# A change to a kernel

A Trainium2 kernel in Tile. Each change is traced through the code before it is run; then its result is given, and at the end why.

## The inputs

From the reference program:

~~~python
D_MODEL = 1024
BATCH = 1
SEQ = 1024
DEPTH = 1
GDN_HEAD_K = 128
GDN_HEAD_V = 128
GDN_HEADS = D_MODEL // GDN_HEAD_V
GDN_CONV = 4
GDN_CHUNK = 64
GDN_QK_DIM = GDN_HEADS * GDN_HEAD_K
GDN_V_DIM = GDN_HEADS * GDN_HEAD_V
GDN_CONV_DIM = 2 * GDN_QK_DIM + GDN_V_DIM
ATT_HEAD_DIM = 128
ATT_HEADS = D_MODEL // ATT_HEAD_DIM
ATT_KV_HEADS = 2
ATT_Q_DIM = ATT_HEADS * ATT_HEAD_DIM
ATT_KV_DIM = ATT_KV_HEADS * ATT_HEAD_DIM
IDX_HEADS = 8
IDX_DIM = 64
TOPK_MAX = 256
Q_BLOCK = 128
ROPE_THETA = 500000.0
ROPE_FRACTION = 4
D_FF = 4 * D_MODEL
EPS = 1e-6
IN_SPLITS = (GDN_CONV_DIM, GDN_V_DIM, GDN_HEADS, GDN_HEADS,
             ATT_Q_DIM, ATT_KV_DIM, ATT_KV_DIM,
             IDX_HEADS * IDX_DIM, IDX_DIM, IDX_HEADS,
             D_MODEL, D_MODEL)
IN_PROJ_DIM = (GDN_CONV_DIM + GDN_V_DIM + 2 * GDN_HEADS + ATT_Q_DIM + 2 * ATT_KV_DIM
               + IDX_HEADS * IDX_DIM + IDX_DIM + IDX_HEADS + 2 * D_MODEL)
kernel_name = "hybrid_gdn_dsa_gated_merge"
def setup_inputs(seed: int = 0) -> dict:
    key = jax.random.key(seed)
    ks = jax.random.split(key, 14)
    f32 = jnp.float32
    def gain(k, n):
        return 1.0 + 0.02 * jax.random.normal(k, (DEPTH, n), f32)
    x = jax.random.normal(ks[0], (BATCH, SEQ, D_MODEL), f32)
    norm_mix_g = gain(ks[1], D_MODEL)
    w_in = jax.random.normal(ks[2], (DEPTH, D_MODEL, IN_PROJ_DIM), f32) * D_MODEL ** -0.5
    conv_w = jax.random.normal(ks[3], (DEPTH, GDN_CONV, GDN_CONV_DIM), f32) * GDN_CONV ** -0.5
    a_log = jnp.log(jax.random.uniform(ks[4], (DEPTH, GDN_HEADS), f32, 1.0, 16.0))
    dt = jnp.exp(jax.random.uniform(ks[5], (DEPTH, GDN_HEADS), f32, math.log(1e-3), math.log(1e-1)))
    dt_bias = dt + jnp.log(-jnp.expm1(-dt))
    gdn_norm_g = gain(ks[6], GDN_HEAD_V)
    q_norm_g = gain(ks[7], ATT_HEAD_DIM)
    k_norm_g = gain(ks[8], ATT_HEAD_DIM)
    w_out = jax.random.normal(ks[9], (DEPTH, D_MODEL, D_MODEL), f32) * D_MODEL ** -0.5
    norm_mlp_g = gain(ks[10], D_MODEL)
    w_mlp_up = jax.random.normal(ks[11], (DEPTH, D_MODEL, D_FF), f32) * D_MODEL ** -0.5
    w_mlp_down = jax.random.normal(ks[12], (DEPTH, D_FF, D_MODEL), f32) * D_FF ** -0.5
    return {"x": x, "norm_mix_g": norm_mix_g, "w_in": w_in, "conv_w": conv_w,
            "a_log": a_log, "dt_bias": dt_bias, "gdn_norm_g": gdn_norm_g,
            "q_norm_g": q_norm_g, "k_norm_g": k_norm_g, "w_out": w_out,
            "norm_mlp_g": norm_mlp_g, "w_mlp_up": w_mlp_up, "w_mlp_down": w_mlp_down}
def setup_inputs(seed=0):
    import zlib
    import numpy as np
    out = dict(_drawn_inputs(seed))
    spreads = {}
    factors = {'norm_mix_g': 3.883,
     'gdn_norm_g': 8.0,
     'q_norm_g': 8.0,
     'k_norm_g': 8.0,
     'norm_mlp_g': 11.997}
    for name, (base, spread) in spreads.items():
        noise = np.random.default_rng([zlib.crc32(name.encode()), seed]).standard_normal(out[name].shape)
        drawn = base * np.exp(spread * noise) if base else spread * noise
        out[name] = __import__('jax').numpy.asarray(drawn.astype(out[name].dtype))
    for name, factor in factors.items():
        out[name] = (out[name] * factor).astype(out[name].dtype)
    return out
~~~

## The kernel

This version passes the check below. Parts that the changes do not touch are left out, as marked.

~~~python
import math
from contextlib import ExitStack
import numpy as np
import concourse.bass as bass
import concourse.tile as tile
from concourse import mybir
F32 = mybir.dt.float32
F32R = mybir.dt.float32r
BF16 = mybir.dt.bfloat16
F16 = mybir.dt.float16
I32 = mybir.dt.int32
AF = mybir.ActivationFunctionType
OP = mybir.AluOpType
# ... lines 14 to 16 left out
P = 128
S = 1024
D = 1024
NB = S // P
# ... lines 21 to 28 left out
LOW = -1.0e38
# ... lines 30 to 43 left out
def body(tc, a, out, dbg=None):
    nc = tc.nc
    ctx = ExitStack()
    V, A, G, PE, SY = nc.vector, nc.scalar, nc.gpsimd, nc.tensor, nc.sync
    def pool(name, bufs=1, side=None, space=None):
        kw = {}
        if space is not None:
            kw["space"] = space
        elif side is not None:
            kw["side"] = side
        if space is not DRAM:
            kw["reuse_waits"] = "tile"
        es = ExitStack()
        p = es.enter_context(tc.tile_pool(name=name, bufs=bufs, **kw))
        return p, es
    def dump(name, ap):
        if dbg and name in dbg:
            SY.dma_start(dbg[name], ap)
    w_in = a["w_in"][0]
    w_out = a["w_out"][0]
    w_up = a["w_mlp_up"][0]
    w_down = a["w_mlp_down"][0]
    x = a["x"][0]
    out = out[0]
    padl, padl_es = pool("padl", side="left")
    ones32 = padl.tile([P, 32], F32, name="padl")
    G.memset(ones32, 1.0)
    cst, cst_es = pool("cst", side="left")
    dr, dr_es = pool("dr", space=DRAM)
    htp, ht_es = pool("htp", side="left")
    mkp, mk_es = pool("mkp", side="left")
    scp, sc_es = pool("scp", side="left")
    w8, w8_es = pool("w8", side="right")
    ix, ix_es = pool("ix", side="right")
    pd, pd_es = pool("pd", bufs=2, space=PSUM)
    p1, p1_es = pool("p1", bufs=2, space=PSUM)
    ps_, ps_es = pool("ps_", bufs=2, space=PSUM)
    def slot(i, shape, dt):
        return w8.tile(shape, dt, name=f"w{i}")
    wv = Weave(tc)
    V_, A_, G_, PE_, SY_ = (wv.engine(e, n) for e, n in ((V, "V"), (A, "A"), (G, "G"), (PE, "PE"), (SY, "SY")))
    def rsq_w(pl, dst, src, n, tag, apart=True):
        t = pl.tile([P, max(n, 4)], F32, name=tag + "t")[:, :n]
        V_.tensor_scalar(dst.bitcast(I32), src.bitcast(I32), -0.5, float(0x5F3759DF), op0=OP.mult, op1=OP.add)
        for _ in range(3):
            if apart:
                yield
            V_.scalar_tensor_tensor(t, dst, -0.5, src, op0=OP.mult, op1=OP.mult)
            if apart:
                yield
            V_.tensor_tensor(t, t, dst, op=OP.mult)
            if apart:
                yield
            V_.scalar_tensor_tensor(dst, t, 1.5, dst, op0=OP.add, op1=OP.mult)
# ... lines 98 to 133 left out
    def load(u):
        if u == 0:
            raws[u] = ix.tile([P, KT, P], F32, name="iq", bufs=2)
            G_.memset(raws[u][:, :, 88:], 0.0)
# ... lines 138 to 141 left out
    def loads():
        G_.memset(ones, 1.0)
        for sign in (1, -1):
            G_.affine_select(ident, ident if sign < 0 else ones, pattern=[[-sign, P]], compare_op=OP.is_ge, fill=0.0,
# ... lines 146 to 207 left out
    def turn_raw():
# ... lines 209 to 224 left out
        yield ("rk", 1)
# ... lines 226 to 231 left out
    def raw_out(k, ps):
# ... lines 233 to 238 left out
        wv.done("rk", k)
    def norm1(half):
        bs = slice(half * 4, half * 4 + 4)
        for tb in (4, 6, 7, 5) if half else range(4):
# ... lines 243 to 247 left out
            if tb in (3, 5):
                junk = ix.tile([P, S], F32, name="ikl")
                V_.tensor_tensor_reduce(out=junk, in0=xs[tb], in1=xs[tb], op0=OP.mult, op1=OP.add, scale=1.0,
                                        scalar=0.0, accum_out=nss[:, tb:tb + 1])
                continue
            junk = scp.tile([P, S], BF16, name="tkeq")
            A_.activation(junk, xs[tb], AF.Square, accum_out=nss[:, tb:tb + 1])
# ... lines 255 to 258 left out
        yield from rsq_w(cst, nr[:, bs], nms[:, bs], 4, "n2", apart=False)
# ... lines 260 to 271 left out
        wv.t = t
# ... lines 273 to 291 left out
    def weights(us):
        for u in us:
# ... lines 294 to 309 left out
            for js in ((0, 1),) if u == 1 else [(j,) for j in range(KT // kn)]:
# ... lines 311 to 318 left out
                for j in js:
                    hi, lo, src = sp[j]
                    eng, nm = (G_, "G") if 0 else (V_, "V")
# ... lines 322 to 388 left out
    def dense():
        jobs = [(0, 0), (1, 0), (0, 1), (1, 1), (1, 2)]
        jobs += [(2, t) for t in range(3)] + [(3, 0)] + [(u, t) for u in (5, 6) for t in range(4)]
        for u, t2 in jobs:
            if u in WIDE:
                yield from wide_dense()
                continue
            nm = units[u][0]
            if u == 0 and t2 == 0:
# ... lines 398 to 401 left out
                for k in range(KT):
                    yield ("rk", k)
# ... lines 404 to 477 left out
    def misc_post():
# ... lines 479 to 493 left out
        yield from rope(ix, ikv, ropeI, NB, 0, 1, 8, "ri", V_)
# ... lines 495 to 545 left out
        PE_.matmul(pg[:, 1, :64], ones, c64(gl_), start=True, stop=True)
        yield
        V_.tensor_copy(c64(gc), pg[:, 0, :64])
        V_.tensor_copy(c64(gx).rearrange("p (h b) -> p b h", h=H), pg[:, 0, :64].rearrange("p (b h) -> p b h", h=H))
        V_.tensor_scalar(c64(ngc), pg[:, 0, :64], -1.0, None, op0=OP.mult)
        A_.activation(c64(egl), pg[:, 1, :64], AF.Exp)
        yield
        V_.tensor_tensor(c64(egd), pg[:, 1, :64], c64(gc), op=OP.subtract)
        A_.activation(eg, gc, AF.Exp)
        yield
        A_.activation(egd, egd, AF.Exp)
        pg = p1.tile([P, 4, P], F32, name="tp")
        PE_.transpose(pg[:64, 0, :], c64(gx), ident)
        yield
        gr = ix.tile([64, P], F32, name="gt")
# ... lines 561 to 567 stand in the diff
    def iq_turn(u, q):
        for p in range(3):
            if u or p:
                yield ("iqw", u - (p == 0), (p - 1) % 3)
            qs = ix.tile([P, 2, 4, P], F32R, name="iqs", bufs=1)
            s_ = slice(2 * p, 2 * p + 2)
            A_.activation(qs[:, :, :, 0:64], q[:, s_], AF.Copy)
            yield
            V_.tensor_tensor(qs[:, :, :, 64:128], q[:, s_], qs[:, :, :, 0:64].bitcast(F32), op=OP.subtract)
            yield
            f = qs.bitcast(F32).rearrange("p b h k -> p (b h k)")
            t = ix.tile([P, S], F32, name="iqn")
            for half in range(2):
                hs = slice(half * HALF, (half + 1) * HALF)
                yield "V"
# ... lines 583 to 598 left out
    def iq_post(u, out):
        q = out.rearrange("p b (h d) -> p b h d", h=4)
        yield ("pout", u + 1, 2)
        yield from rope(ix, q, ropeI, 6, 2, 4, 8, "rq", V_)
# ... lines 603 to 607 left out
        def flush(n):
            while len(pend) > n:
                qb, hd, rl, n_ = pend.pop(0)
                sc = iw[:, qb, hd:hd + 1]
                if hd == 0:
                    V_.tensor_scalar(scores[qb], rl[:, :n_], sc, None, op0=OP.mult)
                else:
                    V_.scalar_tensor_tensor(scores[qb], rl[:, :n_], sc, scores[qb], op0=OP.mult, op1=OP.add)
                if hd == 7:
                    G_.affine_select(scores[qb][:, n_ - P:], scores[qb][:, n_ - P:], pattern=[[-1, P]],
                                     compare_op=OP.is_ge, fill=LOW, base=0, channel_multiplier=1)
                    wv.done("scores", qb)
        for qb in range(2, NB):
# ... lines 621 to 640 left out
    def proj_post(ready, key, nm, t, b0, nb, nh):
# ... lines 642 to 646 left out
        if nm != "av":
# ... lines 648 to 651 left out
            for b in range(nb):
                yield "A"
                for hh in range(nh):
                    junk = ix.tile([P, P], BF16, name="hj")
                    A_.activation(junk, v[:, b, hh, :], AF.Square, accum_out=ss[:, b, hh:hh + 1])
# ... lines 657 to 662 left out
            yield from rsq_w(ix, rf, sf, 16, "hr")
            yield
            V_.tensor_tensor(g, g, rf[:, :, None].to_broadcast([P, 16, P]), op=OP.mult)
            yield
            G_.tensor_tensor(g, g, gain[:, None, :].to_broadcast([P, 16, P]), op=OP.mult)
            yield from rope(ix, v, ropeA, nb, b0, nh, 16, "ra", G_)
        yield
        SY_.dma_start(dst, t)
        wv.done("put", *key)
        yield
        wv.done("stored", *key)
    MK = dr.tile([NB, P, S], BF16, name="MK")
    masks = {qb: scores[qb].bitcast(BF16)[:, :(qb + 1) * P] for qb in range(2, NB)}
    thr = scp.tile([P, 6], F32, name="thr")
    cand = scp.tile([P, 6], F32, name="cand")
    cnt = scp.tile([P, 6], F32, name="cnt")
    tmp = scp.tile([P, 6], I32, name="tki")
    def search(cs, acts):
# ... lines 681 to 693 stand in the diff
                                     op0=OP.is_ge, op1=OP.add, accum_out=cnt[:, qb - 2:qb - 1])
                lim, ok, fail = float(TOPK), OP.is_ge, OP.is_lt
            else:
                for qb in acts:
                    yield "A"
                    junk = scp.tile([P, S], F16, name="tkcm")
                    A_.activation(junk, full[qb], AF.Sign, scale=-1.0, bias=cand[:, qb - 2:qb - 1],
                                  accum_out=cnt[:, qb - 2:qb - 1])
                lim, ok, fail = float(S - 2 * TOPK), OP.is_le, OP.is_gt
            yield
            ci, ti = cand[:, cs].bitcast(I32), tmp[:, cs]
            if bit == 31:
                V_.tensor_scalar(thr[:, cs].bitcast(I32), cnt[:, cs], lim, -1.0, op0=ok, op1=OP.add)
                V_.tensor_scalar(ci, thr[:, cs].bitcast(I32), 1 << 30, None, op0=OP.bitwise_xor)
            else:
# ... lines 709 to 715 left out
        if first_:
            wv.done("search", 0)
            return
        for qb in acts:
            wv.add(8, above(qb))
    def above(act):
        cs = slice(act - 2, act - 1)
        nxt = scp.tile([P, 2], F32, name="nxt", bufs=2)
# ... lines 724 to 727 left out
        V_.tensor_scalar(junk[:, :n], scores[act], thr[:, cs], None, op0=OP.is_gt, op1=OP.add, accum_out=cnt[:, cs])
        for p_, c0 in enumerate((0, HALF)):
            yield "V"
            c1 = min(n, c0 + HALF)
            big = scp.tile([P, HALF], F32, name="tkcm")
            V_.tensor_scalar(big[:, :c1 - c0], scores[act][:, c0:c1], thr[:, cs], BIG, op0=OP.is_le, op1=OP.mult)
            V_.tensor_tensor_reduce(out=big[:, :c1 - c0], in0=scores[act][:, c0:c1], in1=big[:, :c1 - c0],
                                    op0=OP.add, op1=OP.min, scale=1.0, scalar=BIG, accum_out=nxt[:, p_:p_ + 1])
        yield
        V_.tensor_tensor(nxt[:, 0:1], nxt[:, 0:1], nxt[:, 1:2], op=OP.min)
        tm, ti, ni = tmp[:, cs], thr[:, cs].bitcast(I32), nxt[:, 0:1].bitcast(I32)
        V_.tensor_scalar(tm, cnt[:, cs], float(TOPK), -1.0, op0=OP.is_ge, op1=OP.mult)
        yield
        V_.tensor_tensor(ni, ni, ti, op=OP.bitwise_xor)
        yield
        V_.tensor_tensor(ni, ni, tm, op=OP.bitwise_and)
        yield
        V_.tensor_tensor(ti, ti, ni, op=OP.bitwise_xor)
        yield
# ... lines 747 to 752 stand in the diff
        for qb in range(2, NB):
            yield "V"
            junk = scp.tile([P, S], F16, name="tkeq")
            V_.tensor_scalar(junk[:, :(qb + 1) * P], scores[qb], thr[:, qb - 2:qb - 1], None,
                             op0=OP.is_gt, op1=OP.add, accum_out=cnt[:, qb - 2:qb - 1])
        yield
        V_.tensor_scalar(need, cnt, -1.0, float(TOPK), op0=OP.mult, op1=OP.add)
        for qb in range(2, NB):
            n = (qb + 1) * P
            th = thr[:, qb - 2:qb - 1]
            eq = scp.tile([P, S], F16, name="tkeq")
            cum = scp.tile([P, S], F16, name="tkcm")
            yield "V"
            V_.tensor_scalar(eq[:, :n], scores[qb], th, None, op0=OP.is_equal)
            yield "V"
# ... lines 768 to 777 left out
        for qb in range(2):
            m = scp.tile([P, 2, P], BF16, name="tkcm")
            G_.memset(m[:, 0, :], 0.0)
            G_.affine_select(m[:, 1, :], m[:, 0, :], pattern=[[-1, P]], compare_op=OP.is_ge, fill=NEG, base=0,
                             channel_multiplier=1)
            yield
            SY_.dma_start(MK[qb, :, :(qb + 1) * P], m[:, 1 - qb:, :])
        wv.done("masks")
    wv.add(0, loads())
    wv.add(0, gain())
    wv.add(0, weights(range(1, 2)))
    wv.add(2, vectors())
    wv.add(9, warm())
    for half in range(2):
        wv.add(half, norm1(half))
    wv.add(0, turn_raw())
    wv.add(1, weights(range(1)))
    wv.add(1, weights(range(2, 3)))
# ... lines 796 to 802 stand in the diff
    SG = [dr.tile([4, P, S], F32, name=f"SG_{g}") for g in range(2)]
    ZA = [dr.tile([NB, 4, 32, 32], F32, name=f"ZA{h}") for h in range(H)]
    ZU = [dr.tile([NB * 4, 8, 4, 32], F32, name=f"ZU{h}") for h in range(H)]
    TO = [dr.tile([S, P], F32, name=f"TO{h}") for h in range(H - 1)]
    TD = {(h, c): dr.tile([S, P], F32, name=f"TD{c}{h}") for h in range(H) for c in "kqv"}
    blk = lambda t, b: t[:, b * P:(b + 1) * P]
    st = [dict() for _ in range(H)]
    gunits = [(0, "k"), (0, "q"), (0, "v"), (1, "k")]
    for h in range(H):
        gunits += [(g, c) for g, c in ((h + 1, "q"), (h + 2, "k"), (h, "z"), (h + 1, "v"), (h, "a")) if g < H]
        if h == 0:
            gunits += [(g, "b") for g in range(EARLY)]
    gunits += [(h, "b") for h in range(EARLY, H)]
    ctile = {"q": 0, "k": 8, "v": 16}
    cstart = {"q": 0, "k": C_GK, "v": C_GV, "z": C_GZ, "a": C_GATEA, "b": C_GATEB}
# ... lines 818 to 869 left out
    def gate(u):
# ... lines 871 to 875 left out
        for half in range(2):
            hs = slice(half * HALF, (half + 1) * HALF)
# ... lines 878 to 892 left out
    def conv(u):
        h, c = gunits[u]
        ct = ctile[c] + h
        yield ("gp",)
# ... lines 897 to 900 left out
        G_.memset(cu[:, 0:3], 0.0)
# ... lines 902 to 915 left out
        o = (gq if c == "v" else gp).tile([P, S], F32, name={"k": "kt", "q": "qt", "v": "t4"}[c],
# ... lines 917 to 934 left out
    def by_tokens(h, c, o, t, u):
        for half in range(2):
            hs = slice(half * HALF, (half + 1) * HALF)
# ... lines 938 to 952 left out
    def keys(h):
# ... lines 954 to 958 left out
        es = gp.tile([P, NB, P], F32, name="es", bufs=3)
        am = gq.tile([P, NB, P], F32, name="am", bufs=2)
        um = slot(3, [P, NB, P], F32) if h % 3 == 2 else gp.tile([P, NB, P], F32, name="um", bufs=2)
# ... lines 962 to 970 left out
            if b % 4 == 3:
                A_.activation(es[:, b - 3:b + 1, :], es[:, b - 3:b + 1, :], AF.Exp, scale=-1.0)
        yield
        for half in range(2):
            hs = slice(half * 4, half * 4 + 4)
            yield tt.ready
            ps, slot_ = tt.get()
            for i in range(4):
                b = half * 4 + i
                PE_.matmul(ps[:, i, :], blk(kt, b), blk(kt, b), start=True, stop=True)
            yield
            V_.tensor_tensor(am[:, hs, :], ps, es[:, hs, :], op=OP.mult)
            tt.free(slot_)
        rk = gp.tile([P, NB], F32, name="rk", bufs=2)
        ke = gp.tile([P, NB], F32, name="ke", bufs=2)
        yield ("kss", h)
        V_.tensor_scalar(ke, st[h]["kss"], 4 * EPS, None, op0=OP.add)
        yield
        yield from rsq_w(gp, rk, ke, NB, "rk")
        ck = gp.tile([P, NB], F32, name="ck", bufs=2)
        av = gp.tile([P, NB], F32, name="av", bufs=3)
        nb_ = gp.tile([P, NB], F32, name="nb", bufs=3)
        yield
        V_.tensor_tensor(av, rk, beta[:, :, h], op=OP.mult)
        yield
        V_.tensor_tensor(ck, rk, av, op=OP.mult)
        V_.tensor_scalar(av, av, 0.5, None, op0=OP.mult)
        yield
        V_.scalar_tensor_tensor(nb_, ck, -1.0, eg[:, :, h], op0=OP.mult, op1=OP.mult)
        V_.tensor_tensor(am, am, ck[:, :, None].to_broadcast([P, NB, P]), op=OP.mult)
        for half in range(2):
            hs = slice(half * 4, half * 4 + 4)
            G_.affine_select(es[:, hs, :], es[:, hs, :], pattern=[[0, 4], [1, P]], compare_op=OP.is_ge,
                             fill=0.0, base=0, channel_multiplier=-1)
        yield
        st[h].update(aq=es, am=am, av=av, nb=nb_, um=um)
# ... lines 1007 to 1020 left out
        for j in range(31):
            w, m = j // 4 + 1, 31 - j
            G_.tensor_tensor(stmp[:, :w, :m], sx[:, :w, j:j + 1].to_broadcast([P, w, m]),
                             sa[:, j + 1:, j][:, None, :].to_broadcast([P, w, m]), op=OP.mult)
            G_.tensor_tensor(sx[:, :w, j + 1:], sx[:, :w, j + 1:], stmp[:, :w, :m], op=OP.subtract)
# ... lines 1026 to 1028 left out
        G_.memset(um, 0.0)
# ... lines 1030 to 1036 left out
    def squares(h, c):
# ... lines 1038 to 1043 left out
        t, slot_ = ot.get()
# ... lines 1045 to 1047 left out
        ss = st[h][c + "ss"] = gp.tile([P, NB], F32, name=c + "ss", bufs=2 if c == "k" else 3)
        for b in range(NB):
            A_.activation(blk(t, b), blk(t, b), AF.Square, accum_out=ss[:, b:b + 1])
# ... lines 1051 to 1054 left out
    def decayed(h):
# ... lines 1056 to 1058 left out
        kd = gp.tile([P, NB, P], F32, name="kd", bufs=2)
# ... lines 1060 to 1068 left out
    def turn_attention():
        yield ("scan", 0)
        todo = [("k", b) for b in range(0, NB, 2)] + [(g, qb) for qb in (0, 7, 1, 6, 2, 3, 5, 4) for g in range(2)]
        for w, b in todo:
            yield ot.ready
            t, slot_ = ot.get()
# ... lines 1075 to 1090 left out
    def join(h):
# ... lines 1092 to 1102 left out
        for b in range(NB):
            for p_ in range(2):
                lo_, hi_, c_ = slice(64 * p_, 64 * p_ + 32), slice(64 * p_ + 32, 64 * p_ + 64), 64 * p_ + 32 * (b % 2)
# ... lines 1106 to 1108 left out
        for p_ in range(2):
            for e in range(2):
                lo_, c_ = slice(64 * p_, 64 * p_ + 32), 64 * p_ + 32 * e
# ... lines 1112 to 1114 left out
        for b in range(NB):
            for p_ in range(2):
                lo_ = slice(64 * p_, 64 * p_ + 32)
# ... lines 1118 to 1123 left out
        for p_ in range(2):
            lo_, hi_ = slice(64 * p_, 64 * p_ + 32), slice(64 * p_ + 32, 64 * p_ + 64)
# ... lines 1126 to 1149 left out
    def queries(h):
# ... lines 1151 to 1155 left out
        for half in range(2):
            hs = slice(half * 4, half * 4 + 4)
            yield tt.ready
            ps, slot_ = tt.get()
# ... lines 1160 to 1167 left out
    def values(h):
# ... lines 1169 to 1171 left out
        vv = gp.tile([P, NB, P], F32, name="vv", bufs=2)
# ... lines 1173 to 1183 left out
    def scan(h):
# ... lines 1185 to 1192 left out
        oss = gp.tile([P, NB], F32, name="oss", bufs=2)
        d["oss"] = oss
        sta = None
        for b in range(NB):
            p_o = po.tile([P, 2, P], F32, name="oo")
            if b:
# ... lines 1199 to 1202 left out
                r = gp.tile([P, P], F32, name="sr", bufs=1)
                V_.scalar_tensor_tensor(r, p_ks, nb_[:, b:b + 1], vv[:, b, :], op0=OP.mult, op1=OP.add)
                qs = gp.tile([P, P], F32, name="sqs", bufs=1)
# ... lines 1206 to 1212 left out
            vn = gp.tile([P, P], F32, name="svn", bufs=2)
# ... lines 1214 to 1220 left out
            if b < NB - 1:
                sn = gp.tile([P, P], F32, name="sst", bufs=2)
# ... lines 1223 to 1230 left out
                V_.tensor_copy(oo[:, b, :], p_o[:, 1, :])
            yield
            junk = gp.tile([P, P], BF16, name="gj")
            A_.activation(junk, oo[:, b, :], AF.Square, accum_out=oss[:, b:b + 1])
        wv.done("scan", h)
        wv.add(4, output(h))
    def output(h):
        yield ("gate", (h, "a"))
        yield ("qss", h)
        if h:
            yield ("out", h - 1)
        oss, qss, oo, og = (st[h][k] for k in ("oss", "qss", "vv", "kt"))
        fo = gp.tile([P, NB], F32, name="fo", bufs=2)
        fe = gp.tile([P, NB], F32, name="fe", bufs=2)
        V_.tensor_scalar(fe, qss, 4 * EPS, 128 * EPS, op0=OP.add, op1=OP.mult)
        yield
        V_.scalar_tensor_tensor(fe, oss, 1.0 / P, fe, op0=OP.mult, op1=OP.add)
        yield
        yield from rsq_w(gp, fo, fe, NB, "fo")
        yield
        V_.tensor_tensor(oo, oo, fo[:, :, None].to_broadcast([P, NB, P]), op=OP.mult)
        yield
        if h < H - 1:
            of = oo.rearrange("p b c -> p (b c)")
            yield ot.ready
            og, slot_ = ot.get()
            for half in range(2):
                hs = slice(half * HALF, (half + 1) * HALF)
                yield "V"
                V_.transpose(og[:, hs], of[:, hs])
            yield
            dst = TO[h].rearrange("(y i) (r j) -> r i y j", i=32, r=4)
            for r in range(4):
                SY_.dma_start(dst[r], og[32 * r:32 * r + 32].rearrange("p (y j) -> p y j", j=32))
            yield
            ot.free(slot_)
            SY_.dma_start(oo, TO[h].rearrange("(b d) t -> d b t", d=P))
            after(("ol", h))
            yield ("ol", h)
            for half in range(2):
                hs = slice(half * HALF, (half + 1) * HALF)
                yield "V"
                V_.scalar_tensor_tensor(of[:, hs], of[:, hs], g025, zzs[h][:, hs], op0=OP.mult, op1=OP.mult)
            yield
            og = of
        else:
            for half in range(2):
                yield tt.ready
                ps, slot_ = tt.get()
                for i in range(4):
                    PE_.transpose(ps[:, i, :], oo[:, half * 4 + i, :], ident)
                yield
                hs = slice(half * HALF, (half + 1) * HALF)
                V_.scalar_tensor_tensor(og[:, hs], ps.rearrange("p a b -> p (a b)"), g025, zzs[h][:, hs],
                                        op0=OP.mult, op1=OP.mult)
                tt.free(slot_)
                yield
# ... lines 1288 to 1294 stand in the diff
    for u in (6, 5):
        wv.run(until=("put", u))
    ps_es.close()
    p1_es.close()
    ix_es.close()
    tp, tp_es = pool("tp", side="right")
    gp, gp_es = pool("gp", side="right")
    gq, gq_es = pool("gq", side="right")
    pt, pt_es = pool("pt", space=PSUM)
    tt = Ring(pt, [P, 4, P], "tt", 2)
    ot = Ring(gp, [P, S], "ot", 2)
# ... lines 1306 to 1312 stand in the diff
    wv.run(until=("at", 1, 4))
    for c in "kqv":
        wv.run(until=("turned", c, H - 1))
    for es in (gq_es, sc_es, mk_es):
        es.close()
    pB, pB_es = pool("pB", side="left")
    last = len(gunits) - 1
    kTh = [pB.tile([P, S], F32R, name=f"kTh{g}") for g in range(2)]
    kTl = [pB.tile([P, S], F32R, name=f"kTl{g}") for g in range(2)]
    vh = [pB.tile([P, NB, P], F32R, name="vh0"), None]
    vl = [pB.tile([P, NB, P], F32R, name="vl0"), None]
    ATT = [(qb, g) for qb in (0, 7, 1, 6, 2, 3, 5, 4) for g in range(2)]
    first = 1 - ATT[-1][0] // 4
    NA = len(ATT)
    xslot = (3, 1, 2, 5, 6, 7, 0, 4)
    x1, lds, woh, wol = {}, {}, {}, {}
    def kprep():
        yield ("out", H - 2)
        for g in range(2):
# ... lines 1332 to 1334 left out
            for half in range(2):
                hs = slice(half * HALF, (half + 1) * HALF)
# ... lines 1337 to 1341 left out
        yield from vprep(0)
    def vprep(g):
# ... lines 1344 to 1346 left out
        for half in range(2):
            bs = slice(half * 4, half * 4 + 4)
# ... lines 1349 to 1356 left out
        for idx, (qb, g) in enumerate(ATT):
# ... lines 1358 to 1371 left out
    def loadm():
        for idx, (qb, g) in enumerate(ATT):
# ... lines 1374 to 1377 left out
            ts = slice(qb * P, (qb + 1) * P)
# ... lines 1379 to 1391 left out
    def wout_weights():
        free = [("scan", 5), ("V", 1), ("w", last), ("out", H - 1), ("dense", last - 1), ("dense", last - 1)]
        stage = []
        for k in range(KT):
            yield free[k] if k < 6 else ("dense", last)
            stage.append(slot(xslot[k], [P, D], F32))
            SY_.dma_start(stage[k], w_out[k * P:(k + 1) * P, :])
        for k in range(KT):
            wo_ = halves(hpair(f"hh{k}")), halves(hpair(f"hl{k}"))
            for c in range(2):
                cs = slice(c * HALF, (c + 1) * HALF)
                woh[k, c], wol[k, c] = wo_[0][c], wo_[1][c]
                A_.activation(woh[k, c], stage[k][:, cs], AF.Copy)
                yield
                (V_, G_)[c].tensor_tensor(wol[k, c], stage[k][:, cs], woh[k, c].bitcast(F32), op=OP.subtract)
            wv.done("wosplit", k)
    def score():
        npr = 0
        for idx, (qb, g) in enumerate(ATT):
# ... lines 1411 to 1420 left out
            for i in range(4):
# ... lines 1422 to 1427 left out
                for c, (c0, c1) in enumerate(cuts):
                    yield ss.ready
                    s_, slot_ = ss.get()
# ... lines 1431 to 1437 left out
    def reduce(idx, i, c, slot_, s_, pi, mx, c0, c1, end):
        qb, g = ATT[idx]
# ... lines 1440 to 1442 left out
        V_.tensor_tensor_reduce(out=pi[:, c0:c1], in0=s_[:, :c1 - c0], in1=lds["m", qb][:, c0:c1], op0=OP.add,
                                op1=OP.min, scale=-P ** -0.5, scalar=mx[:, 0:1] if c else BIG, accum_out=mx[:, c:c + 1])
# ... lines 1445 to 1454 left out
        A_.activation(pi[:, :n], pi[:, :n], AF.Exp, scale=-1.0, bias=mx[:, c:c + 1], accum_out=nm[:, 1:2])
# ... lines 1456 to 1465 left out
    def values_out():
        for idx, (qb, g) in enumerate(ATT):
# ... lines 1468 to 1474 left out
            for kb in range(qb + 2):
                if kb <= qb:
                    yield ptr.ready
                    ps, slot_ = ptr.get()
# ... lines 1479 to 1504 left out
    def merge(idx, o_):
# ... lines 1506 to 1511 left out
        G_.tensor_tensor(t, t, m1, op=OP.add)
# ... lines 1513 to 1516 left out
        mh, ml = mm[:, 0], mm[:, 1]
        A_.activation(mh, t, AF.Copy)
        yield
        G_.tensor_tensor(ml, t, mh.bitcast(F32), op=OP.subtract)
        lds["mm", idx] = mh, ml
# ... lines 1522 to 1524 left out
    def wout():
        yield ("drained", last, 1)
        for idx, (qb, g) in enumerate(ATT):
            yield ("mm", idx)
            mh, ml = lds["mm", idx]
# ... lines 1530 to 1533 left out
            for j in range(4):
                k = 4 * g + j
                yield ("wosplit", k)
                for c in range(2):
                    for l, r in ((mh, woh), (mh, wol), (ml, woh)):
                        PE_.matmul(pw[c], l[:, j, :], r[k, c], start=k == 0 and l is mh and r is woh,
# ... lines 1540 to 1545 left out
    def residual(qb, pw):
        yield ("x", qb)
        yield 0.2
        for c in range(2):
            cs = slice(c * HALF, (c + 1) * HALF)
# ... lines 1551 to 1556 left out
        wv.t = t
        junk = tp.tile([P, D], BF16, name="th", bufs=2)
        A_.activation(junk, x1[qb], AF.Square, accum_out=nss[:, qb:qb + 1])
# ... lines 1560 to 1570 left out
    def roots(tbs, apart=False):
        for tb in tbs:
            yield ("ss", tb)
        bs = slice(tbs[0], tbs[-1] + 1, max(1, tbs[-1] - tbs[0]))
        V_.tensor_scalar(nms[:, bs], nss[:, bs], 1.0 / D, EPS, op0=OP.mult, op1=OP.add)
        yield from rsq_w(cst, nr[:, bs], nms[:, bs], len(tbs), "n2", apart=apart)
        yield
    def norms():
        qbs = [qb for qb, g in ATT if g]
        for n, grp in enumerate((qbs[0:2], qbs[2:4], qbs[4:6], qbs[6:7])):
            yield from roots(sorted(grp), apart=n < 2)
# ... lines 1582 to 1596 left out
    def norm2():
        for tb in range(first * 4, first * 4 + 4):
            yield ("scaled", tb)
        for c in range(2):
            ys = [x1[first * 4 + i][:, c * HALF:(c + 1) * HALF] for i in range(4)]
            for k in range(4 * c, 4 * c + 4):
                ring = (ss, ptr)[k % 2]
                yield ring.ready
                ps, slot_ = ring.get()
# ... lines 1606 to 1625 left out
    def early_columns():
# ... lines 1627 to 1630 left out
        for m in (0, 2):
# ... lines 1632 to 1637 left out
            for k in range(4):
# ... lines 1639 to 1644 left out
                ps, slot_ = ring.get()
# ... lines 1646 to 1650 left out
        for j in js:
            yield ("turned", 1)
            yield "V"
            t4 = part(first, 1)[j]
            V_.tensor_tensor(t4, t4, y22[j], op=OP.subtract)
        yield
        wv.done("early", 4)
    def early_rounded(m, k, ps, ring, slot_):
        cs = slice(min(EARLIER) % 4 * P, (max(EARLIER) % 4 + 1) * P)
        hi, lo = (t[:, cs] for t in comb[m, k])
        yield 0.2
        yield "A"
        A_.activation(hi, ps[:, cs], AF.Copy)
        yield
        yield "V"
# ... lines 1666 to 1672 stand in the diff
    wv.run(until=("V", 0))
    for es in (pj_es, po_es, pc_es, pt_es, gp_es):
        es.close()
    pM, pM_es = pool("pM", side="right")
    pA, pA_es = pool("pA", side="right")
    pS, pS_es = pool("pS", space=PSUM)
    ss = Ring(pS, [P, HALF], "s", 2)
    pT, pT_es = pool("pT", space=PSUM)
    ptr = Ring(pT, [P, HALF], "pt", 2)
    pO, pO_es = pool("pO", bufs=2, space=PSUM)
    vh[1] = pA.tile([P, NB, P], F32R, name="vh1")
    vl[1] = pA.tile([P, NB, P], F32R, name="vl1")
    wv.add(1, vprep(1))
    wv.add(4, score())
    wv.add(2, norms())
    wv.add(0, loadm())
    wv.add(0, loadx())
    wv.add(1, wout_weights())
    wv.add(3, values_out())
    wv.add(9, wout())
    wv.run(until=("scored",))
    wv.shared = True
    wv.run(until=("smax", NA - 1))
    pB_es.close()
    h2p, h2_es = pool("h2", side="left")
    mq, mq_es = pool("mq", side="left")
    for j in range(4):
        th, tl = (h2p.tile([P, 2, HALF], F32R, name=f"{n}{j}") for n in ("ha", "la"))
# ... lines 1701 to 1707 stand in the diff
    wv.add(2, early_columns())
    NP = FF // (2 * P)
    tok = lambda t: t ^ first
    mp = None
    def mslot(i, shape, dt=F32):
        return (mq if i < 3 else pM if i > 16 else mp).tile(shape, dt, name=f"m{i}")
    UP = ("p1", "p2", "p3", "p6", "p7", "p5", "p4")
    SEQ = [(q, p) for q in range(4) for p in UP[:2]]
    SEQ += [(q, p) for p in UP[2:5] for q in range(3)] + [(q, p) for q in range(3) for p in UP[5:]]
    SEQ += [(3, p) for p in UP[2:]] + [(q, p) for q in range(4, NP) for p in UP]
    NSEQ = len(SEQ)
    OS = (2, 10, 11, 12, 13)
    OR = len(OS)
    uraw, uop = {}, {}
    RS = lambda q: (8, 9) if q == 2 else ((6, 7) if q == 1 or q > 2 and q % 2 == 0 else (0, 1))
# ... lines 1723 to 1747 left out
    def up_sums(q, t):
# ... lines 1749 to 1756 left out
        for dst, x_, y, op, need, key in ((a21, a21, a22, OP.add, None, "s1"), (a11, a21, a11, OP.subtract, "p1", "s2"),
# ... lines 1758 to 1760 left out
            yield "G"
            G_.tensor_tensor(dst, x_, y, op=op)
# ... lines 1763 to 1788 left out
    def norm2b():
        tb = ATT[-1][0]
        i, r = tb % 4, nr[:, tb:tb + 1]
        yield from roots([tb])
# ... lines 1793 to 1814 left out
    def last_columns(m, i, row):
        yield ss.ready
        ps, slot_ = ss.get()
# ... lines 1818 to 1831 left out
    def columns(m, rows):
# ... lines 1833 to 1837 left out
        for k in range(4):
            ring = (ss, ptr)[k % 2]
            yield ring.ready
            ps, slot_ = ring.get()
# ... lines 1842 to 1885 left out
    def evacuated(i, q, p, ps):
# ... lines 1887 to 1921 left out
        for x_, o in {"p2": ((c11, (0, 0)),), "p5": ((u, (1, 0)), (w, (1, 1))), "p4": ((v, (0, 1)),)}.get(p, ()):
            wv.add(2, squared(q, x_, o))
    def squared(q, x_, o):
# ... lines 1925 to 1928 left out
        yield from stored_hidden(q, o)
# ... lines 1930 to 1940 left out
        at = {(0, 0): 1, (0, 1): 2, (1, 0): 0, (1, 1): 3}
# ... lines 1942 to 2018 left out
    def split(kind, m, src, name):
# ... lines 2020 to 2027 left out
        {"V": V_, "G": G_}[name].tensor_tensor(lo, src, hi.bitcast(F32), op=OP.subtract)
# ... lines 2029 to 2031 left out
    def hidden_ops():
        for m in range(len(UNITS)):
            yield ("a", m)
            yield from split("s", m, araw[m], "V")
            wv.done("aread", m)
    def down_ops():
        for m, (g, p, u) in enumerate(UNITS):
            k, c = ((0, 0), (1, 0), (0, 1), (1, 0), (0, 1), (0, 0), (1, 1))[p]
            yield ("b", g, k, c, u) if p in (0, 1, 6) else ("tsum", g, (3, 4, 1, 2)[p - 2], u)
            yield from split("t", m, braw[g, k, c, u], "V" if m % 2 or m + 4 >= len(UNITS) else "G")
# ... lines 2042 to 2058 left out
    def banks(n):
        return [pO.tile([P, HALF], F32, name="o") if i < 2 else pd.tile([P, HALF], F32, name="dd") for i in range(4)]             if n % 2 else [(ptr, ss)[i // 2].get()[0] for i in range(4)]
# ... lines 2061 to 2082 left out
    def down(g):
        U = GROUPS[g][1] // 2
        for i_, p in enumerate(ORDER[g]):
# ... lines 2086 to 2090 left out
            for tbs in ((0, 1), (2,), (3,)) if end else (range(4),):
                for u in range(U):
# ... lines 2093 to 2096 left out
                    for j in range(2):
                        for tb in tbs:
                            ts = slice(tb * P, (tb + 1) * P)
# ... lines 2100 to 2111 left out
    def added(n, tb, ps, g, p):
        yield 0.2
        ends = {5: (1, 1), 1: (0, 0), 3: (1, 0), 6: (0, 1)}.get(p) if g == NG - 1 else None
# ... lines 2115 to 2121 left out
                q = 4 * tok(t) + tb
                SY_.dma_start(out[q * P:(q + 1) * P, c * HALF:(c + 1) * HALF], xt)
        wv.done("bk", n, tb)
        if ends == (1, 1):
            turned(tb)
    def mlp():
        yield ("wout",)
        for n in range(NSEQ):
            yield from product(n)
        for g in range(NG):
            yield from down(g)
    ATT2 = [ATT[2 * j][0] for j in range(NB)]
    wv.add(0, up_loads())
    wv.add(1, up_ops())
    wv.add(9, mlp())
# ... lines 2137 to 2143 stand in the diff
    wv.add(2, basis())
    wv.add(0, x_loads())
    wv.add(1, a_loads())
    wv.add(1, hidden_ops())
    wv.add(0, down_loads())
    wv.add(5, down_ops())
    for g in range(NG):
        wv.add(4, down_sums(g))
# ... lines 2152 to 2172 stand in the diff
        self.chains.append([prio, len(self.chains), gen, self.now, None, self.now])
    def done(self, *key):
        self.ev[key] = self.now
    def issue(self, name, ins, dur, lat, port=False):
        prev = self.last.get(name)
        if prev is not None:
            self.tc.add_manual_dep(ins.ins, prev, mybir.DependencyInfo(
                mybir.DependencyClass.NoSync, mybir.DependencyReason.DATA), reason="order")
        self.last[name] = ins.ins.name
        start = max(self.busy.get(name, 0.0), self.now)
        if port and self.shared:
            self.port = [i for i in self.port if i[1] > self.now]
            for a, b in self.port:
                if start + dur <= a:
                    break
                start = max(start, b)
            self.port = sorted(self.port + [(start, start + dur)])
        end = start + dur
        self.busy[name] = end
        if name == "PE":
            self.now = end
        self.t = max(self.t, end + lat)
        return ins
    def transfer(self, name, ins):
        sides = [x[0].ap for x in (ins.ins.outs, ins.ins.ins)]
        n = math.prod(c for _, c in sides[0])
        run = max(1, min(ap[-1][1] if ap[-1][0] == 1 else 1 for ap in sides))
        work = n / run / 16 * (15 + 4 * run / 20.5) / 1e3
        begin = max(max(self.busy.get(name, 0.0), self.now) + 1.45, self.server)
        self.server = begin + 0.7 * work
        self.landed = begin + work
        start = max(self.busy.get(name, 0.0), self.now)
        return self.issue(name, ins, 0.42, max(0.0, self.landed - start - 0.42))
    def run(self, until=None):
        while self.chains and (until is None or until not in self.ev):
            best, soon = None, None
            for c in self.chains:
# ... lines 2210 to 2218 left out
                elif c[4] is not None:
                    free = self.busy.get(c[4], 0.0)
                    c[3] = max(c[3], free)
                    if not self.shared or free <= self.now + 1e-6:
# ... lines 2223 to 2244 left out
class Ring:
    def __init__(self, pool, shape, name, bufs):
        self.pool, self.shape, self.name, self.bufs, self.n, self.freed = pool, shape, name, bufs, 0, set()
    def ready(self):
        return self.n < self.bufs or self.n - self.bufs in self.freed
    def get(self):
        self.n += 1
        return self.pool.tile(self.shape, F32, name=self.name, bufs=self.bufs), self.n - 1
    def free(self, i):
        self.freed.add(i)
class _Ordered:
    def __init__(self, wv, eng, name):
        self.wv, self.eng, self.name = wv, eng, name
    def port(self, op, args, kw):
        if self.name == "G":
            return op != "memset"
        ins = [t for t in args[1:] if hasattr(t, "shape")] + [kw[k] for k in ("in0", "in1") if k in kw]
        if op in ("tensor_tensor", "scalar_tensor_tensor", "tensor_tensor_reduce"):
            return sum(t.space != PSUM for t in ins if t.shape[1:] != (1,)) > 1
        return op in ("tensor_scalar", "tensor_copy") and ins[0].space != PSUM and "accum_out" not in kw
# ... lines 2265 to 2271 stand in the diff
            n = 1
            for d in o.shape[1:]:
                n *= d
# ... lines 2275 to 2295 stand in the diff
    i = np.arange(P)
    c["c_triu"] = (i[:, None] <= i[None, :]).astype(np.float32)
    fa = [float.fromhex(s) for s in (
        "0x1.0p+0", "0x1.c2ef76p-2", "0x1.8d275ep-3", "0x1.5dc95ap-4", "0x1.341190p-5", "0x1.0f5386p-6",
        "0x1.ddee9cp-8", "0x1.a4ee40p-9", "0x1.72ba44p-10", "0x1.46831ap-11", "0x1.1f91f0p-12",
        "0x1.fa8b84p-14", "0x1.be2188p-15", "0x1.88ec22p-16", "0x1.5a0f4ep-17", "0x1.30c94ep-18")]
    def table(f):
        ang = np.arange(S, dtype=np.float32)[:, None] * np.array(f, np.float32)[None, :]
        cs, sn = np.cos(ang), np.sin(ang)
        t = np.stack([np.concatenate([cs, cs], 1), np.concatenate([-sn, sn], 1)]).astype(np.float32)
        return np.ascontiguousarray(t.reshape(2, NB, P, -1).transpose(2, 0, 1, 3))
    c["c_ropea"] = table(fa)
    c["c_ropei"] = table(fa[::2])
    xi = np.zeros((4, 32, 8, 32), np.float32)
    for r in range(4):
# ... lines 2311 to 2316 left out
def kernel(**inputs):
    import concourse.bacc as bacc
    from concourse.bass_utils import run_bass_kernel_spmd
# ... lines 2320 to 2332 left out
~~~

## The check

Each version is built for the chip and then run in the instruction-level simulator with its race detector on. The run must end, and the outputs must be finite and agree with the reference within bounds. A version can fail by a data race, a semaphore race, a deadlock, NaN or inf, wrong values, a read of memory that it has not written, or a refusal by the build. The simulator fills memory that was never written with NaN and refuses most reads of bytes that still belong to an earlier tile. Tile gives a tile its slot at its first write; tiles of one tag take their slots in the order in which the code first writes them, while other ready work may be reordered; a deadlock over slots is found when the kernel is built. The race detector takes semaphore waits and drains, with what follows from them, as order. Queue order serves between TensorE's matmuls and transposes, except in the row-tile case below; on another engine it does not order a compute instruction's write after an earlier compute instruction's read, whatever the distance. It also counts as data races, when nothing orders them, two engines on one PSUM bank and 32-partition quadrant, reads included; two matmuls from different row tiles of one tiling mode into one bank and quadrant; and two Pool instructions in which different Q7 cores both read or both write the same 16 partitions, the cores being counted from each operand's start partition. A wait on an engine's compute instruction covers its earlier compute instructions. Most reads of SBUF or PSUM bytes last written under another tensor's name are refused, padding included.

## Change 1, to the kernel above

~~~diff
--- before.py
+++ after.py
@@ -561,7 +561,7 @@
         V_.tensor_copy(gr, pg[:64, 0, :])
         yield
         SY_.dma_start(GC.rearrange("h (b p) -> (h b) p", p=P), gr)
-    full = {qb: mkp.tile([P, S if qb > 5 else (qb + 1) * P], F32, name=f"sc{qb}") for qb in range(2, NB)}
+    full = {qb: mkp.tile([P, S if qb > 4 else (qb + 1) * P], F32, name=f"sc{qb}") for qb in range(2, NB)}
     scores = {qb: t[:, :(qb + 1) * P] for qb, t in full.items()}
     QI = {(u, p): dr.tile([S, P], F32, name=f"QI{u}{p}") for u in range(2) for p in range(3)}
     iqts = {}
@@ -681,13 +681,14 @@
         first_ = not acts
         if first_:
             V_.memset(cand, 0.0)
+            G_.memset(full[5][:, 6 * P:], LOW)
             G_.memset(full[6][:, 7 * P:], LOW)
-        for qb in acts or (5,):
+        for qb in acts or (4,):
             yield ("scores", qb)
         for bit in range(31, -1, -1):
             yield
             if first_:
-                for qb in range(2, 6):
+                for qb in range(2, 5):
                     yield "V"
                     junk = scp.tile([P, S], F16, name="tkeq")
                     V_.tensor_scalar(junk[:, :(qb + 1) * P], scores[qb], cand[:, qb - 2:qb - 1], None,
@@ -747,6 +748,7 @@
         wv.done("search", act)
     def select():
         yield ("search", 0)
+        yield ("search", 5)
         yield ("search", 6)
         yield ("search", 7)
         need = scp.tile([P, 6], F32, name="need")
@@ -796,7 +798,7 @@
     wv.add(1, wide_weights())
     wv.add(1, weights(range(5, len(units))))
     wv.add(9, dense())
-    for c in ((slice(0, 4), ()), (slice(4, 6), (6, 7))):
+    for c in ((slice(0, 3), ()), (slice(3, 6), (5, 6, 7))):
         wv.add(8, search(*c))
     wv.add(8, select())
     M1 = [dr.tile([4, P, S], F32, name=f"M1_{g}") for g in range(2)]
@@ -1288,7 +1290,6 @@
         SY_.dma_start(M1[h // 4][h % 4], og)
         yield
         wv.done("out", h)
-    wv.estimates("i")
     wv.add(1, gweights())
     wv.add(9, gdense())
     wv.add(8, turn_attention())
@@ -1306,7 +1307,6 @@
     pc, pc_es = pool("pc", bufs=2, space=PSUM)
     po, po_es = pool("po", bufs=1, space=PSUM)
     pj_, pj_es = pool("pj", bufs=1, space=PSUM)
-    wv.estimates("g")
     wv.done("gp")
     wv.run(until=("join", H - 1))
     wv.run(until=("masks",))
@@ -1666,7 +1666,6 @@
         V_.tensor_tensor(lo, ps[:, cs], hi.bitcast(F32), op=OP.subtract)
         ring.free(slot_)
     EARLIER = sorted(qb for qb, g in ATT[:-1] if not g and qb // 4 != first and qb != ATT[-1][0])
-    wv.estimates("a")
     wv.add(1, kprep())
     wv.add(0, loadq())
     wv.run(until=("out", H - 1))
@@ -1701,7 +1700,6 @@
         for i in range(2):
             h2h[2 * j + i, first], h2l[2 * j + i, first] = th[:, i, :], tl[:, i, :]
     wv.run(until=("pv", NA - 2))
-    wv.estimates("u")
     wv.add(8, norm2())
     for tb in EARLIER[::-1]:
         wv.add(2, early(tb))
@@ -2137,7 +2135,6 @@
     wv.run(until=("pv", NA - 1))
     wv.run(until=("mm", NA - 1))
     pA_es.close()
-    wv.estimates("m")
     mp, mp_es = pool("mp", side="right")
     wv.done("mp")
     wv.add(-1, norm2b())
@@ -2152,21 +2149,12 @@
     wv.run()
     for es in (pO_es, pT_es, pS_es, pd_es, mp_es, pM_es, tp_es, w8_es, mq_es, h2_es, ht_es, dr_es, cst_es, padl_es):
         es.close()
-COST = {"r": 0.417, "r0": 2.5, "r1": 13.4, "t": 0.835, "f": 1.67, "plat": 0.25, "a0": 0.13, "a1": 1200.0, "alat": 0.15, "v0": 0.07, "v1": 960.0, "vlat": 0.12, "g0": 0.33, "g1": 476.0, "glat": 0.2, "h0": 0.15, "h1": 1000.0}
-STAGES = {
-    "i": {"r": 0.41326, "r0": 2.54562, "r1": 13.18244, "t": 0.82214, "f": 1.67201, "plat": 0.25219, "a0": 0.12966, "a1": 1168.29105, "alat": 0.1426, "v0": 0.07115, "v1": 957.01575, "vlat": 0.11884, "g0": 0.30886, "g1": 460.30667, "glat": 0.20131, "h0": 0.14948, "h1": 1010.34563},
-    "g": {"r": 0.40417, "r0": 2.4992, "r1": 13.65329, "t": 0.79053, "f": 1.6142, "plat": 0.24542, "a0": 0.12276, "a1": 1189.70108, "alat": 0.14597, "v0": 0.07127, "v1": 969.32323, "vlat": 0.12364, "g0": 0.33944, "g1": 475.40729, "glat": 0.19816, "h0": 0.15085, "h1": 995.4624},
-    "u": {"r": 0.41288, "r0": 2.4688, "r1": 13.46252, "t": 0.85131, "f": 1.6739, "plat": 0.2436, "a0": 0.13402, "a1": 1173.84684, "alat": 0.14938, "v0": 0.06786, "v1": 957.15156, "vlat": 0.11966, "g0": 0.35388, "g1": 466.07658, "glat": 0.19935, "h0": 0.14608, "h1": 1047.0238},
-    "m": {"r": 0.42375, "r0": 2.5223, "r1": 12.11164, "t": 0.81482, "f": 1.62785, "plat": 0.23731, "a0": 0.12284, "a1": 1174.16974, "alat": 0.15722, "v0": 0.07315, "v1": 922.31325, "vlat": 0.11484, "g0": 0.32471, "g1": 487.51367, "glat": 0.19991, "h0": 0.14517, "h1": 1010.05349},
-}
 class Weave:
     def __init__(self, tc):
         self.tc, self.now, self.idle, self.t = tc, 0.0, 0.0, 0.0
         self.busy, self.last, self.ev, self.chains = {}, {}, {}, []
-        self.shared, self.port, self.cost = False, [], dict(COST)
+        self.shared, self.port = False, []
         self.server, self.landed = 0.0, 0.0
-    def estimates(self, stage):
-        self.cost = {**COST, **STAGES.get(stage, {})}
     def engine(self, eng, name):
         return _Ordered(self, eng, name)
     def add(self, prio, gen):
@@ -2265,7 +2253,6 @@
     def __getattr__(self, op):
         f = getattr(self.eng, op)
         name, wv = self.name, self.wv
-        c = wv.cost
         def call(*args, **kw):
             ins = f(*args, **kw)
             o = args[0] if args else kw["out"]
@@ -2275,21 +2262,19 @@
             if name == "PE":
                 fast = op == "matmul" and args[1].dtype == F32R
                 if op == "matmul" and not fast and "tile_position" not in kw:
-                    return wv.issue(name, ins, (n * c["f"] + 5) / 1e3, c["plat"])
+                    return wv.issue(name, ins, (n * 1.67 + 5) / 1e3, 0.25)
                 if op == "matmul" and "tile_position" in kw:
-                    return wv.issue(name, ins, 0.03 if n <= 64 else 0.11, c["plat"])
-                return wv.issue(name, ins, (n * c["r" if fast else "t"] + c["r1" if wv.shared else "r0"]) / 1e3,
-                                c["plat"])
+                    return wv.issue(name, ins, 0.03 if n <= 64 else 0.11, 0.25)
+                return wv.issue(name, ins, (n * (0.417 if fast else 0.835) + (13.4 if wv.shared else 2.5)) / 1e3, 0.25)
             if name == "SY":
                 return wv.transfer(name, ins)
             if name == "A":
-                return wv.issue(name, ins, c["a0"] + n / c["a1"] + (0.1 if "accum_out" in kw else 0), c["alat"])
+                return wv.issue(name, ins, 0.13 + n / 1200 + (0.1 if "accum_out" in kw else 0), 0.15)
             if name == "V":
-                return wv.issue(name, ins, (0.17 if n < 16 and wv.shared else c["v0"]) + n / c["v1"], c["vlat"],
-                                self.port(op, args, kw))
+                return wv.issue(name, ins, (0.17 if n < 16 and wv.shared else 0.07) + n / 960, 0.12, self.port(op, args, kw))
             if op == "tensor_tensor":
-                return wv.issue(name, ins, c["g0"] + n / c["g1"], c["glat"], True)
-            return wv.issue(name, ins, c["h0"] + n / c["h1"], c["glat"])
+                return wv.issue(name, ins, 0.33 + n / 476, 0.2, True)
+            return wv.issue(name, ins, 0.15 + n / 1000, 0.2)
         return call
 def constants():
     c = {}
~~~

### Trace

1. Hunks in order, without judgement.
 - `full`: `sc5` in `mkp` grows from [P, 768] to [P, 1024] F32; the view `scores[5]` stays 768 wide.
 - `search`: adds a GpSimd memset of `full[5][:, 6 * P:]`; the first search waits on block 4 and counts blocks 2 to 4.
 - `select`: adds a wait on event `("search", 5)`.
 - `wv.add(8, search(*c))`: slices become 0:3 and 3:6; `acts` becomes (5, 6, 7), so `above` is spawned three times.
 - Five `wv.estimates` calls, `COST`, `STAGES` and `self.cost` go; `_Ordered.call` uses constants in their place. No buffer is touched, but the emission order can move.

2. The cost hunks. Does any name survive its definition? `c = wv.cost`, `estimates` and all printed `c[...]` uses leave together; the five printed calls leave too. `1.67`, `0.417`, `0.835`, `13.4`, `2.5` equal the former `COST` entries, as do `0.13 + n / 1200`, `0.07`, `0.33 + n / 476` and `0.15 + n / 1000`. The stage tables had moved these by a few percent, so chain interleaving can shift. Every instruction still gets its edge from `add_manual_dep(ins.ins, prev, ...)`, a fixed order per engine name. No dangling name is visible.

3. Space. `sc5` goes from 768*4 = 3072 to 1024*4 = 4096 bytes per partition, which is 1 KiB more in `mkp`. The sizes of `cst`, `htp`, `w8` and `ix` are mostly in omitted lines, so no total can be formed. This stays an unseen risk, not a finding.

4. Padding bytes of `sc5`. Who writes columns 768 to 1023 before the Sign pass reads the whole `full[5]`? `G_.memset(full[5][:, 6 * P:], LOW)` covers 6*128 = 768 up to 1024, 256 columns. The first search runs this before its first yield. The second search yields `("scores", 5)`, `("scores", 6)`, `("scores", 7)` before its loop. The first search is also added first at the same priority, so the memset is emitted ahead of the read. Blocks 0 to 5 in 0:768 come from the head sums, and the last block's `affine_select` touches 640:768. The regions are disjoint. F32 memset on SBUF by GpSimd is legal. Closed.

5. Threshold arithmetic for block 5. The Sign sum is (#score < cand) - (#score > cand) over 1024 columns. The padded 256 at LOW count like masked scores, so `S - 2 * TOPK` still compares against 1024 entries. The loop is the same for 6 and 7, only with 256 padded columns instead of 128. The columns are `qb - 2` = 3, 4, 5, exactly 3:6. The first group's are 0, 1, 2, exactly 0:3. `cand` is zeroed whole by `V_.memset(cand, 0.0)`. Does the first search read an unfinished score? It waits on `("scores", 4)`; `pend` is popped from the front and the query blocks run 2 upwards, so 2 and 3 finished earlier. Values close.

6. Events. `select` needs `("search", 5)`. `for qb in acts: wv.add(8, above(qb))` spawns `above(5)`, which ends with `wv.done("search", act)`. For act 5 the halves are 0:512 and 512:min(768, 1024) = 512:768; `big[:, :256]` is written and read inside one step. No event is left unmet at the generator level.

7. Slots used by `above`. `tkcm` for `big` is written by one Vector instruction and consumed by the next with no yield between, so interleaving does not stretch it. `nxt = scp.tile([P, 2], F32, name="nxt", bufs=2)` differs: it lives from the first `accum_out=nxt[:, p_:p_ + 1]` through the min, the two ops on `ni`, to `V_.tensor_tensor(ti, ti, ni, ...)`, across five or more yields. Formerly acts (6, 7) gave two live tiles for two slots. Now three live tiles share two slots. Can the third be first written while the other two are live?

8. Emission order by hand. The three chains are added together, same `prio` 8, same ready time. Each yields `"V"` before each half. In `run`, `c[3] = max(c[3], free)` followed by `if not self.shared or free <= self.now + 1e-6` shows that while `shared` is False (it is set True only in the attention stage) a chain waiting on V takes the present free time as its ready time and does not re-queue behind later work. All three thus become ready on the same time, and when one emits and yields, its next ready time is later than the others'. The order this gives:
 - counts of 5, 6, 7;
 - half 0 of 5: first write of nxt#0;
 - half 0 of 6: first write of nxt#1;
 - half 0 of 7: first write of nxt#2;
 - then halves 1 and the tails.
 The body of the selection (four of the omitted run lines) is not printed, so the exact tie rule is not certain.

9. Consequence of that order. nxt#2's first write needs a slot released by nxt#0 or nxt#1. Release of nxt#0 needs its last reader, the final xor of `above(5)`. That xor is on Vector, and `issue` chains every Vector instruction to the previous one, so the xor must come after nxt#2's first write. The write waits for the release, the release waits for the xor, and the xor waits for the write: a cycle. Tile's reordering of ready work cannot open it because the manual edges are fixed.

10. Could a strictly older-first order escape? Then 5 would run count, half 0, half 1, and its tail steps would alternate with 6's count and halves. The tail has four emitting steps before nxt#0 is dead, each behind a bare `yield` that waits on the previous result. Chain 6 offers three V pieces and chain 7 a count before nxt#2's first write. That margin is thin, and it rests on a selection rule opposite to what step 8's line suggests. Escape is possible but unlikely.

11. Remaining places. `select` writes `need` and reuses `cnt` only after all four events. `masks[5]` is `scores[5].bitcast(BF16)[:, :768]`, still within the enlarged tile. `cnt` columns of the two searches are disjoint, and Tile supplies the semaphores between Vector and Scalar. Nothing further is found.

12. Weighing. Thresholds, padding and events hold. The ranked fault is three overlapping `nxt` lifetimes in `bufs=2` under a fixed Vector order, which the build would report as a slot deadlock. The lesser risks are the 1 KiB in `mkp` and the shifted emission order. The forecast is a deadlock, with a pass only if the chains happen to stagger enough.

Verdict before the run: it deadlocks (chance of passing: 17 in 100).

### Result

The version deadlocked.

~~~text
DeadlockException: Deadlock detected!
Tile nxt_7875 (needed by I-7924, InstCustomDveAnt from kernel.py::2257) is waiting for a slot of tag 'nxt' (without tag= or offset=, a tile's tag is its name) of pool 'scp' (bufs=2); all of that tag's slots are held by nxt_7873, nxt_7874.
Tile w2_8048 (needed by I-8049, InstDMACopy from kernel.py::2257) is waiting for a slot of tag 'w2' (without tag= or offset=, a tile's tag is its name) of pool 'w8' (bufs=1); all of that tag's slots are held by w2_7838.
If the tiles on a line above must be live at the same time, raise bufs= for their tag or give some of them another tag.
  line 2314, in kernel: with tile.TileContext(nc, schedule_with_timeline_sim=True) as tc:
~~~

## Trying a fix

Steps 7 to 9 found this: `nxt_7875` is the third `above` chain's tile, and `nxt_7873` and `nxt_7874` hold both slots of `bufs=2` in `scp`. Three chains for `acts` (5, 6, 7) need three slots, so `bufs=3` keeps the change whole.

~~~diff
--- before.py
+++ after.py
@@ -722,5 +722,5 @@
     def above(act):
         cs = slice(act - 2, act - 1)
-        nxt = scp.tile([P, 2], F32, name="nxt", bufs=2)
+        nxt = scp.tile([P, 2], F32, name="nxt", bufs=3)
         n = (act + 1) * P
         c = act - 2
~~~

Each of the three `above` chains then has its own `nxt` slot, so no first write waits on a later Vector instruction. The cost is one slot of 8 bytes, padded to 32, per partition in `scp`. The `w2_8048` line likely follows from the blocked Vector queue. What remains is the larger `sc5`, which no message has faulted, and the shifted emission order, which could hide a second slot deadlock. Chance of passing: 82 in 100.

The patched version passed the check.

The run confirms the slot repair, and also that the `w2` wait was a consequence: it went away with no edit of its own. The patched version was not run on a chip. The patch cures the fault for the check, adds no order and keeps the whole change, at one more small slot in `scp`. Making each `above` chain wait for the one before should also remove the slot wait, but it would add order and was not run. The removal of the estimates was not tested alone.

## Why change 1 failed

The rule that decides the case is that a tile waiting for a slot of its tag cannot be written until an earlier tile of that tag has had its last use. The message shows the slots held, and the engine order comes from `add_manual_dep` in `issue`, which places each Vector instruction after the one emitted before it. Before the change, `acts` of (6, 7) protected these lines: two chains, two slots.

On a chip. The build stops while the instructions are being ordered, so no program exists and nothing reaches a chip.

The trace in hindsight. The verdict before the run was right. Steps 7 and 9 decided it and hold.
- Step 5 is false in "The loop is the same for 6 and 7, only with 256 padded columns instead of 128": block 6 pads 128, but `full[7]` is 1024 wide and pads none.
- Step 8's "four of the omitted run lines" is unsupported: the printed gaps there are 9 and 22 lines, and nothing shows that four of them are the selection.
- Step 2's "a few percent" is low: `r1` of stage "m" was 12.11164 against 13.4, 9.6 percent.

Steps 8 and 10 rested on the left-out selection code. The message confirms that two tiles held both slots, not the exact order. The pass of the patched version closes step 3's space doubt, and shows that the shifted emission order brought no second deadlock.

To carry over. When a change adds a concurrent chain to a set that shares a pool tag, count the tiles of that tag that can be live together across the yields against its `bufs`, especially where manual order edges fix the engine's order.
